# A change to a kernel

A Trainium2 kernel in Tile. Each change is traced through the code before it is run; then its result is given, and at the end why.

## The inputs

From the reference program:

~~~python
D_MODEL = 1024
BATCH = 1
SEQ = 256
DEPTH = 2
N_META = 16
CHUNK = 64
PAD_FRONT = (-N_META) % CHUNK
BRANCH_WIDTH = 512
N_BRANCH = 4
D_FF = 4 * D_MODEL
NORM_EPS = 1e-6
RET_HEADS = 4
RET_DK = 64
RET_DV = 128
RET_ROPE_BASE = 10000.0
S5_GROUP = 16
S5_GROUPS = BRANCH_WIDTH // S5_GROUP
S5_STATE = 64
SSD_HEADDIM = 64
SSD_HEADS = BRANCH_WIDTH // SSD_HEADDIM
SSD_GROUPS = 2
SSD_STATE = 128
SSD_CONV = 4
SSD_CONV_DIM = BRANCH_WIDTH + 2 * SSD_GROUPS * SSD_STATE
HG_HEADS = 4
HG_DK = BRANCH_WIDTH // HG_HEADS
HG_DV = BRANCH_WIDTH // HG_HEADS
IN_SIZES = (RET_HEADS * RET_DK, RET_HEADS * RET_DK, RET_HEADS * RET_DV, RET_HEADS * RET_DV,
            BRANCH_WIDTH,
            BRANCH_WIDTH, SSD_CONV_DIM, SSD_HEADS,
            HG_HEADS * HG_DK, HG_HEADS * HG_DK, HG_HEADS * HG_DV, HG_HEADS * HG_DV,
            N_BRANCH * D_MODEL)
IN_DIM = sum(IN_SIZES)
kernel_name = 'hybrid_ret_s5_ssd_hgrn2_trunk'
_first_inputs = setup_inputs
~~~

The reference program's inputs, by name, type and shape:

~~~text
x: float32 [1, 256, 1024]
meta_tokens: float32 [16, 1024]
w_in: float32 [2, 1024, 9736]
w_branch: float32 [2, 4, 512, 1024]
w_out: float32 [2, 1024, 1024]
norm_pre_mix: float32 [2, 1024]
norm_post_mix: float32 [2, 1024]
norm_pre_mlp: float32 [2, 1024]
norm_post_mlp: float32 [2, 1024]
w_up: float32 [2, 1024, 4096]
w_down: float32 [2, 4096, 1024]
ret_gn_w: float32 [2, 512]
s5_lam_re: float32 [2, 32, 64]
s5_lam_im: float32 [2, 32, 64]
s5_b_re: float32 [2, 32, 64, 16]
s5_b_im: float32 [2, 32, 64, 16]
s5_c_re: float32 [2, 32, 16, 64]
s5_c_im: float32 [2, 32, 16, 64]
s5_d: float32 [2, 512]
s5_log_step: float32 [2, 32]
s5_glu_w: float32 [2, 512, 1024]
s5_glu_b: float32 [2, 1024]
ssd_conv_w: float32 [2, 4, 1024]
ssd_conv_b: float32 [2, 1024]
ssd_dt_bias: float32 [2, 8]
ssd_a_log: float32 [2, 8]
ssd_d: float32 [2, 8]
ssd_norm_w: float32 [2, 512]
hgrn_lb: float32 [2, 512]
hgrn_norm_w: float32 [2, 512]
~~~

## The kernel

This version passes the check below. Parts that the changes do not touch are left out, as marked.

~~~python
from contextlib import ExitStack, nullcontext
import numpy as np
import concourse.bass as bass
import concourse.tile as tile
from concourse import mybir
from concourse._compat import with_exitstack
F32 = mybir.dt.float32
F32R = mybir.dt.float32r
I32 = mybir.dt.int32
AF = mybir.ActivationFunctionType
ALU = mybir.AluOpType
PSUM = bass.MemoryType.PSUM
D = 1024
DEPTH = 2
NMETA = 16
T = 272
NX = 256
EPS = 1e-6
CH = 64
O_RQ, O_RK, O_RV, O_RG = 0, 256, 512, 1024
O_S5, O_SZ, O_XBC, O_DT = 1536, 2048, 2560, 3584
O_HQ, O_HF, O_HI, O_HG = 3592, 4104, 4616, 5128
O_GATE = 5640
B_S5, B_HG, B_SSD, B_RET = 1, 3, 2, 0
def chunk_order():
    order = []
    for l in range(DEPTH):
        def win(off, n):
            return [("in", l, off + 128 * i) for i in range(n)]
        def gates(n):
            return win(O_GATE + n * D, 8)
        def branch(n):
            return [("br", l, n, m) for m in range(0, 8, 2)]
        order += win(O_HF, 4) + win(O_HQ, 4) + win(O_HI, 4) + win(O_XBC, 8) + win(O_S5, 4) + win(O_HG, 4)
        order += gates(B_HG) + win(O_SZ, 4) + branch(B_HG) + gates(B_SSD)
        order += win(O_RQ, 2) + win(O_RK, 2) + win(O_RV, 4) + branch(B_SSD) + win(O_RG, 4) + gates(B_RET)
        order += gates(B_S5) + [("glu", l, i) for i in range(4)] + branch(B_RET) + branch(B_S5)
        order += [("out", l, m) for m in range(8)]
        order += [("up", l, m) for m in range(32)]
        order += [("dn", l, m, c) for m in range(8) for c in range(4)]
    return order
ORDER = chunk_order()
GRP = 1
PARAMS = {}
# ... lines 45 to 50 left out
NPAR = _n
CONSTS = {}
# ... lines 53 to 57 left out
NCONST = _n
SSDC = {"inde": (0, 384), "indo": (384, 384), "rm": (768, 272), "rst": (1040, 272)}
NSSDC = 1312
NST, NHI, NLO = 3, 3, 2
PD, PS = 1500, 400
HN, FP = 3000, 3000
RES_DVE, RES_END = 6, 6
RES_PE = ("mb", "mb", "mc")
STORE = ((3, 5), (6, 8), (5, 6))
HOLD = 2
OK = 4
HL, EH = (2, 3), (3, 4)
AK, WARM = 5, 14
LH, LO, LU = (2,), (2,), (2,)
ENG = mybir.EngineType
LEVELS = (0, 1, 2, 4, 8, 16, 32)
def shape_constants():
    f = np.float32
    p = np.arange(128)
    c = np.zeros((128, NCONST), f)
    def put(name, a):
        o, w = CONSTS[name]
        c[:, o:o + w] = a
# ... lines 81 to 128 left out
def layout(inp):
# ... lines 130 to 158 left out
    def put(l, name, v):
        o, n = PARAMS[name]
        par[l, :, o:o + n] = v
    def cols(v):
        return v.reshape(-1, 128).T
    for l in range(DEPTH):
# ... lines 165 to 175 left out
        put(l, "s5d", np.tile(a["s5_d"][l].reshape(16, 32), (1, 4)).T)
        put(l, "lb0", cols(a["hgrn_lb"][0]))
        put(l, "lb1", cols(a["hgrn_lb"][1]))
    bc = np.zeros((DEPTH, 2, 64, 4, 4, 4, 2, 16), np.float32)
    for i, nm in enumerate(("s5_b_re", "s5_b_im", "s5_c_re", "s5_c_im")):
        v = a[nm].reshape(DEPTH, 4, 4, 2, *a[nm].shape[2:])
        v = v.transpose(0, 3, 4, 1, 2, 5) if i < 2 else v.transpose(0, 3, 5, 1, 2, 4)
# ... lines 183 to 192 left out
EXP_C = (1.9875691500e-4, 1.3981999507e-3, 8.3334519073e-3, 4.1665795894e-2, 1.6666665459e-1, 5.0000001201e-1)
MAGIC = 12582912.0
PIO2 = (1.5703125, 4.83751296997e-4, 7.54978995489e-8)
SIN_C = (-1.9515295891e-4, 8.3321608736e-3, -1.6666654611e-1)
COS_C = (2.443315711809948e-5, -1.388731625493765e-3, 4.166664568298827e-2)
GELU_A, GELU_B = 0.7978845608028654, 0.044715
class Net:
    def __init__(self, ctx, tc, io, dbg=None):
        self.tc, self.nc, self.io, self.dbg = tc, tc.nc, io, dbg or {}
        nc = self.nc
        pool = lambda n, b=1, **k: ctx.enter_context(tc.tile_pool(name=n, bufs=b, **k))
        self.cp = pool("cp")
        self.wp = pool("wp")
        self.xp = pool("xp")
        self.tp = pool("tp")
        self.sp = pool("sp")
        self.pg = pool("pg", 3, space=PSUM)
        self.pm = pool("pm", 2, space=PSUM)
        self.uid = 0
        self.h = self.cp.tile([128, 8, T], F32, name="h")
        self.cst = self.cp.tile([128, NCONST], F32, name="cst")
        self.par = self.cp.tile([128, DEPTH, NPAR], F32, name="par")
        self.lvl = self.cp.tile([128, len(LEVELS), 128], mybir.dt.uint8, name="lvl")
        hv = io["h"].rearrange("p (k t) -> p k t", k=8)
        with tc.high_priority(offset=30000):
            nc.sync.dma_start(out=self.par, in_=io["par"])
        with tc.high_priority(offset=10000):
            for k in range(0, 8, 2):
                nc.sync.dma_start(out=self.h[:, k:k + 2], in_=hv[:, k:k + 2])
        self.wi = 0
        self.wq = []
        self.hold = {}
    def slot(self, k, shape, dt=F32):
        self.uid += 1
        return self.tp.tile(shape, dt, tag=f"S{k}", bufs=1, name=f"S{k}_{self.uid}")
    def s5t(self, tag):
        self.uid += 1
        return self.xp.tile([128, 1088], F32, tag=tag, bufs=1, name=f"{tag}_{self.uid}")
    def load_after(self, out, in_, dep):
        self.nc.gpsimd.tensor_copy(out[(slice(None),) + (slice(0, 1),) * (len(out.shape) - 1)],
                                   dep[(slice(None),) + (slice(0, 1),) * (len(out.shape) - 1)])
        self.nc.scalar.dma_start(out=out, in_=in_)
    def t1(self, shape, dt=F32, tag="T1", bufs=6):
        self.uid += 1
        return self.sp.tile(shape, dt, tag=tag, bufs=bufs, name=f"{tag}_{self.uid}")
    def bank(self, tag="ma"):
        self.uid += 1
        return self.pm.tile([128, 512], F32, tag=tag, bufs={"ma": 2, "mb": 2, "mc": 1}[tag], name=f"{tag}_{self.uid}")
    def gbank(self):
        self.uid += 1
        return self.pg.tile([128, 512], F32, tag="g", name=f"g_{self.uid}")
    def c(self, name):
        o, w = CONSTS[name]
        return self.cst[:, o:o + w]
    def p(self, l, name, i=None):
        o, w = PARAMS[name]
        return self.par[:, l, o:o + w] if i is None else self.par[:, l, o + i:o + i + 1]
    def dump(self, name, ap):
        if name in self.dbg:
            self.nc.sync.dma_start(out=self.dbg[name], in_=ap)
    def behind(self, *key):
        return self.tc.issue_after(self.hold[key].ins) if key in self.hold else nullcontext()
    def chunk(self, *want):
        nc = self.nc
        assert ORDER[self.wi] == want, (ORDER[self.wi], want)
        if not self.wq:
            with self.tc.high_priority(offset=PD if self.wi else 20000):
                g = self.wi // GRP
                if g == 6:
                    lv = self.slot(7, [128, len(LEVELS), 128], I32)
                    nc.sync.dma_start(out=lv, in_=self.io["lvl"].rearrange("p (l s) -> p l s", l=len(LEVELS)))
                    nc.gpsimd.tensor_copy(self.lvl, lv)
                st = self.wp.tile([128, 1024], F32, tag="wst", bufs=NST, name=f"wst{g}")
                nc.sync.dma_start(out=st, in_=self.io["w"][g])
                self.wq = [st]
        st = self.wq.pop(0)
        with self.tc.high_priority(offset=PS):
            hi = self.wp.tile([128, 1024], F32R, tag="whi", bufs=NHI, name=f"whi{self.wi}")
            lo = self.wp.tile([128, 1024], F32R, tag="wlo", bufs=NLO, name=f"wlo{self.wi}")
            with self.behind(self.wi, 0):
                a = nc.scalar.activation(hi, st, AF.Copy)
            with self.behind(self.wi, 1):
                nc.vector.tensor_tensor(out=lo, in0=st, in1=hi.bitcast(F32), op=ALU.subtract)
            if self.wi == 0:
                self.begin = a
        self.wi += 1
        return hi, lo
    def gemm(self, out, w, wk, x, xk, n, start=True, stop=True, after=None, late=False):
        hi, lo = w
        at = x if callable(x) else lambda k: (x[0][:, k, x[2]], x[1][:, k, x[2]])
        for k in range(n):
            a = hi[:, (wk + k) * 128:(wk + k + 1) * 128]
            b = lo[:, (wk + k) * 128:(wk + k + 1) * 128]
            r, s = at(xk + k)
            st, en = start and k == 0, stop and k == n - 1
            with self.tc.issue_after(after[1].ins) if after and k == after[0] else nullcontext():
                self.nc.tensor.matmul(out, lhsT=a, rhs=r, start=st, stop=False)
            self.nc.tensor.matmul(out, lhsT=a, rhs=s, start=False, stop=False)
            if not late:
                end = self.nc.tensor.matmul(out, lhsT=b, rhs=r, start=False, stop=en)
        if late:
            for k in range(n):
                end = self.nc.tensor.matmul(out, lhsT=lo[:, (wk + k) * 128:(wk + k + 1) * 128], rhs=at(xk + k)[0],
                                            start=False, stop=stop and k == n - 1)
        return end
    def proj(self, l, off, x, n=T, late=False, after=None):
        ps = self.gbank()[:, :n]
        self.gemm(ps, self.chunk("in", l, off), 0, x, 0, 8, late=late, after=after)
        return ps
    def split(self, src, hi, lo, scale=1.0):
        nc = self.nc
        nc.scalar.activation(hi, src, AF.Copy, scale=scale)
        if scale == 1.0:
            nc.vector.tensor_tensor(out=lo, in0=src, in1=hi.bitcast(F32), op=ALU.subtract)
        else:
            nc.vector.scalar_tensor_tensor(out=lo, in0=src, scalar=scale, in1=hi.bitcast(F32), op0=ALU.mult,
                                           op1=ALU.subtract)
    def rsqrt(self, ps, n, r, eps=True, table=None):
        a = self.nc.scalar.activation(r, ps, AF.Ln, scale=1.0 / n, bias=self.eps if eps else 0.0)
        if table:
            with self.tc.issue_after(a.ins):
                self.tables(table)
        self.act = self.nc.scalar.activation(r, r, AF.Exp, scale=-0.5)
    def tables(self, name):
        self.tc.keep_in_program_order(self.nc.scalar.preload_act_table_set(name))
    def xhl(self, l, nm):
        return (self.xp.tile([128, 8, T], F32R, tag="xh", name=f"xh_{nm}{l}"),
                self.xp.tile([128, 8, T], F32R, tag="xl", name=f"xl_{nm}{l}"))
    def run(self):
        nc = self.nc
        self.eps = self.cp.tile([128, 1], F32, name="eps")
        nc.vector.memset(self.eps, EPS)
        nc.scalar.preload_act_table_set("natural_log")
        self.kpad = [self.cp.tile([128, 2, 384], F32, name=f"kpad{i}") for i in range(2)]
        self.onesr = self.cp.tile([128, 128], F32R, name="onesr")
        self.vpad = [self.cp.tile([128, 512], F32, name=f"vpad{i}") for i in range(2)]
# ... lines 329 to 332 left out
        z, ps = self.kpad[0][:, 0, T:384], self.bank("mc")[0:384 - T, 0:384 - T]
        for _ in range(WARM):
            nc.tensor.matmul(ps, lhsT=z, rhs=z, start=True, stop=True)
        for l in range(DEPTH):
            self.layer(l)
    def layer(self, l):
        nc = self.nc
        last = l == DEPTH - 1
        t0 = NMETA if last else 0
        N = T - t0
        full, sl = slice(0, T), slice(t0, T)
        h = self.h
        if l == 0:
            with self.tc.high_priority(offset=1440):
                nc.sync.dma_start(out=self.cst, in_=self.io["cst"])
            self.pre = self.pre_tiles(0, "npre", full, False)
            with self.tc.high_priority(offset=3000):
                for k in range(8):
                    for f in self.pre[2]:
                        f(k)
            self.hold.update({(2, 0): self.sq, (1, 1): self.add, (2, 1): self.add})
        nh, nl, _, ps = self.pre
        ps = ps()
        xh, xl = self.xhl(l, "u")
        r = self.t1([128, T], tag="rs", bufs=2)
        with self.tc.high_priority(offset=3000):
            self.rsqrt(ps, D, r, table="exp_and_others" if l == 0 else None)
            if l:
                self.tables("exp_and_others")
            if EH[l]:
                self.hold[self.wi + EH[l], 0] = self.act
        def norm():
            for k in range(8):
                u = self.t1([128, T], tag="sq", bufs=3)
                nc.vector.scalar_tensor_tensor(out=u, in0=h[:, k], scalar=self.p(l, "npre", k), in1=r, op0=ALU.mult,
                                               op1=ALU.mult)
                self.split(u, xh[:, k], xl[:, k])
        u_raw = lambda k: (nh(k), nl(k))
        u_all, u_sl = (xh, xl, full), (xh, xl, sl)
        hg = self.hgrn_in(l, u_raw, r, norm, t0)
        if l == 0:
            self.scalars()
        yhg = self.hgrn(l, hg)
        ysd = self.ssd(l, self.ssd_in(l, u_all))
        if l == 0:
            self.s5_params()
        s5y = self.s5(l, self.s5_in(l, u_all))
        g = self.gate_silu(l, O_HG, u_sl, N, 5)
        yhg = self.finish(l, "hg", yhg, self.hf(l, "hgn"), g, sl)
        G = self.gates(l, B_HG, u_sl, N, (3, 4))
        z = self.gate_silu(l, O_SZ, u_sl, N, 1)
        self.acc = self.xp.tile([128, 8, T], F32, tag="big", name=f"acc{l}")
        self.merge(l, B_HG, yhg, G, sl, True)
        ysd = self.ssd_fin(l, ysd, z, sl)
        if not last:
            idle, self.ahead = self.s5_prep(l + 1, 0)
        G = self.gates(l, B_SSD, u_sl, N, (10, 12))
        rt = self.ret_in(l, u_all, t0)
        self.merge(l, B_SSD, ysd, G, sl, False)
        yr = self.ret(l, rt)
        yr = self.finish(l, "ret", yr, self.hf(l, "gnw"), self.gate_silu(l, O_RG, u_sl, N, 5), sl)
        G = self.gates(l, B_RET, u_sl, N, (3, 4))
        G5 = self.gates(l, B_S5, u_sl, N, (10, 12))
        s5y = self.glu(l, s5y, (8, 2), sl)
        self.merge(l, B_RET, yr, G, sl, False)
        self.merge(l, B_S5, s5y, G5, sl, False)
        mh, ml = self.xhl(l, "m")
        for k in range(8):
            self.split(self.acc[:, k, sl], mh[:, k, sl], ml[:, k, sl], scale=0.5)
        first = []
        def project(m, ps):
            first.append(self.gemm(ps, self.chunk("out", l, m), 0, (mh, ml, sl), 0, 8,
                                   after=(OK, first[0]) if m == 1 else None, late=m in LO))
        mw, ps = self.sums_of(l, "npost", N, project)
        nh, nl, fs, ps2 = self.pre_tiles(l, "npm", sl, True)
        self.residual(mw, ps, sl, fs)
        if not last:
            self.fill(idle[0])
        ps = ps2()
        e4, e2 = (self.t1([128, T], tag=t, bufs=b)[:, :N] for t, b in (("e4", 1), ("tmp", 4)))
# ... lines 413 to 415 left out
        for m in range(32):
            ps = self.gbank()[:, :N]
            self.gemm(ps, self.chunk("up", l, m), 0, lambda k: (nh(k), nl(k)), 0, 8, late=m in LU)
            if m % 4 == 0:
                i = m // 2
                hid.append(tuple(self.slot(k, [128, 4, T], F32R) if k < 15 else
                                 self.xp.tile([128, 4, T], F32R, tag="yh", name=f"hid{l}") for k in (i, i + 1)))
# ... lines 423 to 425 left out
            nc.gpsimd.tensor_tensor(out=q, in0=a, in1=a, op=ALU.mult)
            self.split(q, hid[-1][0][:, m % 4, :N], hid[-1][1][:, m % 4, :N])
        def down(m, ps):
            for c in range(4):
                w = self.chunk("dn", l, m, c)
                for i in range(2):
                    a, b = hid[2 * c + i]
                    self.gemm(ps, w, 4 * i, (a, b, slice(0, N)), 0, 4, start=(c == 0 and i == 0),
                              stop=(c == 3 and i == 1))
        dw, ps = self.sums_of(l, "npom", N, down, e4)
        if last:
            fs = None
        else:
            self.pre = self.pre_tiles(l + 1, "npre", full, False)
            fs = self.pre[2]
        self.residual(dw, ps, sl, fs, eps=False)
        if not last:
            self.fill(idle[1])
    def pre_tiles(self, l, wname, sl, big):
# ... lines 445 to 452 left out
        acc, last, seen = self.t1([128, T], tag="ssq", bufs=2)[:, :n], {}, []
        def hi(k):
            nc.scalar.activation(nh(k), self.h[:, k, sl], AF.Copy, scale=self.p(l, wname, k))
        def sq(k):
            last["q"] = q = self.t1([128, T], tag="sq", bufs=3)[:, :n] if seen else acc
            self.sq = nc.scalar.activation(q, self.h[:, k, sl], AF.Square)
            if 0 < len(seen) < 7:
                e = nc.gpsimd if l or big else nc.vector
                self.add = e.tensor_tensor(out=acc, in0=acc, in1=q, op=ALU.add)
            seen.append(k)
        def lo(k):
            nc.vector.scalar_tensor_tensor(out=nl(k), in0=self.h[:, k, sl], scalar=self.p(l, wname, k),
                                           in1=nh(k).bitcast(F32), op0=ALU.mult, op1=ALU.subtract)
        def sums():
            ps = self.bank("ma")[:, :n]
            with self.tc.high_priority(offset=3000):
                nc.tensor.matmul(ps, lhsT=self.c("ones"), rhs=acc, start=True, stop=False)
                self.ones = nc.tensor.matmul(ps, lhsT=self.c("ones"), rhs=last["q"], start=False, stop=True)
            return ps
        return nh, nl, (hi, sq, lo), sums
    def sums_of(self, l, wname, N, mm, extra=None):
        nc = self.nc
        big = self.xp.tile([128, 8, T], F32, tag="big", name=f"big_{wname}{l}")
# ... lines 476 to 495 left out
    def fill(self, f):
        with self.tc.high_priority(offset=FP):
            f(self.tc.issue_after(self.ones.ins), self.tc.issue_after(self.act.ins))
    def residual(self, mw, ps, sl, fs, eps=True):
        nc = self.nc
        r = self.t1([128, T], tag="rs", bufs=2)[:, :sl.stop - sl.start]
        out = self.io["out"].rearrange("p (k t) -> p k t", k=8)
        def mul(e, k):
            e.tensor_tensor(out=mw[:, k], in0=mw[:, k], in1=r, op=ALU.mult)
        def add(e, k):
            e.tensor_tensor(out=self.h[:, k, sl], in0=self.h[:, k, sl], in1=mw[:, k], op=ALU.add)
# ... lines 507 to 542 left out
    def store(self, out, mw, sl, m, n):
        d = self.nc.sync.dma_start(out=out[:, 0:m], in_=mw[:, 0:m])
        for a, b in STORE:
            with self.tc.issue_after(d.ins):
                d = self.nc.sync.dma_start(out=out[:, a:b], in_=self.h[:, a:b, sl])
    def gates(self, l, n, u, N, gs):
        G = [self.slot(k, [128, 4, T]) for k in gs]
        for m in range(8):
            ps = self.proj(l, O_GATE + n * D + m * 128, u, N)
            self.nc.scalar.activation(G[m // 4][:, m % 4, :N], ps, AF.Tanh, scale=0.5)
        return G
    def merge(self, l, n, y, G, sl, first):
        nc = self.nc
        N = sl.stop - sl.start
        for m in range(8):
            g = G[m // 4][:, m % 4, :N]
            if m % 2 == 0:
                w = self.chunk("br", l, n, m)
            ps = self.gbank()[:, :N]
            self.gemm(ps, w, 4 * (m % 2), (y[0], y[1], sl), 0, 4)
            a = self.acc[:, m, sl]
            if first:
                nc.vector.scalar_tensor_tensor(out=a, in0=g, scalar=1.0, in1=ps, op0=ALU.add, op1=ALU.mult)
            else:
                t = self.t1([128, T], tag="tmp", bufs=4)[:, :N]
                nc.vector.scalar_tensor_tensor(out=t, in0=g, scalar=1.0, in1=ps, op0=ALU.add, op1=ALU.mult)
                nc.gpsimd.tensor_tensor(out=a, in0=a, in1=t, op=ALU.add)
    def gate_silu(self, l, off, u, N, k):
        nc = self.nc
        g = self.slot(k, [128, 4, T])[:, :, :N]
        for i in range(4):
            ps = self.proj(l, off + 128 * i, u, N)
            nc.scalar.activation(g[:, i], ps, AF.Tanh, scale=0.5)
            nc.vector.scalar_tensor_tensor(out=g[:, i], in0=g[:, i], scalar=1.0, in1=ps, op0=ALU.add, op1=ALU.mult)
        return g
    def ypair(self, l, nm):
        return (self.xp.tile([128, 4, T], F32R, tag="yh", bufs=1, name=f"yh_{nm}{l}"),
                self.xp.tile([128, 4, T], F32R, tag="yl", bufs=1, name=f"yl_{nm}{l}"))
    def turn(self, out, x, rhs=None):
        if rhs is None:
            self.nc.tensor.transpose(out, x, self.c("ident"))
        else:
            self.nc.tensor.matmul(out, lhsT=x, rhs=rhs, start=True, stop=True)
    def tokens(self, fm, rhs, dst01, dst2, tag="ma"):
        nc = self.nc
        ps = self.bank(tag).rearrange("p (s e) -> p s e", s=4)
        for s in range(2):
            self.turn(ps[:, s], fm[:, 128 * s:128 * s + 128], rhs)
        self.turn(ps[0:16, 2], fm[:, 256:272], rhs)
        nc.scalar.activation(dst01, ps[:, 0:2], AF.Copy)
        nc.scalar.activation(dst2, ps[0:16, 2], AF.Copy)
    def scores(self, *many, rows=128):
        nc = self.nc
        for s, (c0, q0) in enumerate(((0, 0), (272, 128), (416, 256))):
            for ps, k, q, base in many:
                b = slice(base, base + rows)
                nc.tensor.matmul(ps[:, c0:c0 + T - q0], lhsT=k[b, 128 * s:128 * s + 128], rhs=q[b, q0:T], start=True,
                                 stop=True)
    def attend(self, *many):
        nc = self.nc
        for s, (t, p0) in enumerate(((0, 0), (128, 272), (256, 416))):
            for out, v01, v2, P in many:
                nc.tensor.matmul(out[:, t:T], lhsT=v01[s] if s < 2 else v2, rhs=P[:, p0:p0 + T - t], start=s == 0,
                                 stop=s == 2)
    def total(self, ps, x):
        hi, lo = (self.t1([128, T], F32R, tag=t, bufs=b) for t, b in (("tmp", 4), ("sq", 3)))
        self.split(x, hi, lo)
        self.nc.tensor.matmul(ps, lhsT=self.onesr, rhs=hi, start=True, stop=False)
        self.nc.tensor.matmul(ps, lhsT=self.onesr, rhs=lo, start=False, stop=True)
    def headnorms(self, y, sq, r):
        nc = self.nc
        for hd in range(4):
            ps = self.bank()[:, :T]
            self.total(ps, sq[hd])
            a = nc.scalar.activation(r[:, hd], ps, AF.Copy)
        self.rsqrts([r[:, 0:2], r[:, 2:4]], 128, a)
        nc.vector.tensor_tensor(out=y, in0=y, in1=r, op=ALU.mult)
    def rsqrts(self, rs, n, after):
        sc = self.nc.scalar
        with self.tc.high_priority(offset=HN):
            for name, f, kw in (("natural_log", AF.Ln, dict(scale=1.0 / n, bias=self.eps)),
                                ("exp_and_others", AF.Exp, dict(scale=-0.5))):
                with self.tc.issue_after(after.ins):
                    t = sc.preload_act_table_set(name)
                with self.tc.issue_after(t.ins):
                    for r in rs:
                        after = sc.activation(r, r, f, **kw)
    def finish(self, l, nm, y, w, gate, sl):
        nc = self.nc
        yh, yl = self.ypair(l, nm)
        for i in range(4):
            yi = y[:, i, sl]
            nc.vector.scalar_tensor_tensor(out=yi, in0=yi, scalar=w[:, i:i + 1], in1=gate[:, i], op0=ALU.mult,
                                           op1=ALU.mult)
            self.split(yi, yh[:, i, sl], yl[:, i, sl])
        self.dump(f"y_{nm}h_{l}", yh.bitcast(F32))
        self.dump(f"y_{nm}l_{l}", yl.bitcast(F32))
        return yh, yl
    def hf(self, l, name):
        o, w = PARAMS[name]
        o -= PARAMS["gnw"][0]
        return self.half[:, l, o:o + w]
    def scalars(self):
# ... lines 646 to 649 left out
        self.half = self.cp.tile([128, DEPTH, n], F32, name="half")
        v.tensor_scalar(out=self.half, in0=self.par[:, :, o:o + n], scalar1=0.5, scalar2=None, op0=ALU.mult)
        e = self.cp.tile([128, 24], F32, name="lbt")
# ... lines 653 to 667 left out
        self.stp = self.cp.tile([128, DEPTH, 17], F32, name="stp")
        o = PARAMS["ls"][0]
        self.exp_acc(self.stp, self.par[:, :, o:o + 17], [DEPTH, 17])
    def exp_acc(self, out, src, shape):
# ... lines 672 to 674 left out
        w = self.sp.tile([128, 5, 34], F32, tag="ex", bufs=1, name=f"ex{self.uid}")
# ... lines 676 to 690 left out
    def s5_params(self):
        nc = self.nc
        v, g = nc.vector, nc.gpsimd
        DD = [128, DEPTH, 16]
# ... lines 695 to 699 left out
        def tt(o, a, b, op):
            g.tensor_tensor(out=o, in0=a, in1=b, op=op)
        def ts(o, a, s1, op0, s2=None, op1=None):
            if op1 is None:
                g.tensor_scalar(out=o, in0=a, scalar1=s1, scalar2=None, op0=op0)
            else:
                g.tensor_scalar(out=o, in0=a, scalar1=s1, scalar2=s2, op0=op0, op1=op1)
# ... lines 707 to 712 left out
        k, r, z, sn, cs = new(), new(), new(), new(), new()
# ... lines 714 to 757 left out
        pw = self.cp.tile([128, 2, 5, DEPTH, 16], F32, name="s5p")
# ... lines 759 to 762 left out
        def cmul(oR, oI, aR, aI, bR, bI):
            tt(oR, aR, bR, ALU.mult)
            tt(d, aI, bI, ALU.mult)
            tt(oR, oR, d, ALU.subtract)
            tt(oI, aR, bI, ALU.mult)
            tt(d, aI, bR, ALU.mult)
            tt(oI, oI, d, ALU.add)
        P = lambda i: (pw[:, 0, i], pw[:, 1, i])
# ... lines 771 to 775 left out
        c5 = self.cp.tile([128, 2, 4, DEPTH, 16], F32, name="s5c")
# ... lines 777 to 797 left out
        self.eb = self.cp.tile([128, 2, DEPTH, 16, 8], F32, name="s5eb")
        self.ea = self.cp.tile([128, 2, DEPTH, 16, 9], F32, name="s5ea")
# ... lines 800 to 824 left out
        m4 = self.cp.tile([128, DEPTH, 16], F32, name="s5m")
# ... lines 826 to 828 left out
    def s5_table(self, l, b, slot):
# ... lines 830 to 832 left out
        E = [slot[:, 288 * i:288 * i + 288].rearrange("p (q a b) -> p q a b", q=4, a=9) for i in range(2)]
        tm = slot[:, 576:864].rearrange("p (q a b) -> p q a b", q=4, a=9)
        A = [self.ea[:, r, l, pr].unsqueeze(3).to_broadcast(sh) for r in range(2)]
        B = [self.eb[:, r, l, pr].unsqueeze(2).to_broadcast(sh) for r in range(2)]
# ... lines 837 to 843 left out
    def s5_prep(self, l, b, after=None):
        nc = self.nc
        v, g = nc.vector, nc.gpsimd
        pr = slice(4 * b, 4 * b + 4)
        raw = self.s5t("s5a")
        with self.tc.issue_after(after.ins) if after else nullcontext():
            nc.scalar.dma_start(out=raw[:, 0:512], in_=self.io["bc"][l][:, 512 * b:512 * b + 512])
        R4 = raw[:, 0:512].rearrange("p (a q x) -> p a q x", a=4, q=4)
        def outer(e, f, x, out, tmp, r):
            n = f.shape[2]
            sh = [128, 4, n, 32]
            F = [f[:, i, :, l, pr].rearrange("p n q -> p q n").unsqueeze(3).to_broadcast(sh) for i in range(2)]
            X = [x[:, i].unsqueeze(2).to_broadcast(sh) for i in range(2)]
            e.tensor_tensor(out=out, in0=X[r], in1=F[0], op=ALU.mult)
            e.tensor_tensor(out=tmp, in0=X[1 - r], in1=F[1], op=ALU.mult)
            e.tensor_tensor(out=out, in0=out, in1=tmp, op=ALU.add if r else ALU.subtract)
        view = lambda a: a.rearrange("p (q n x) -> p q n x", q=4, n=4)
        bs = self.s5t("s5g")[:, 0:1024].rearrange("p (r q n x) -> p r q n x", r=2, q=4, n=4)
        for r in range(2):
            outer(v, self.c5, R4[:, 0:2], bs[:, r], view(raw[:, 512:1024]), r)
        slot = [self.s5t(t) for t in ("s5b", "s5c", "s5d")]
        tab = self.s5t("s5e")
        tab2 = slot[2][:, 0:512]
        E = self.s5_table(l, b, tab)
        cx = [c[:, 0:640].rearrange("p (q n x) -> p q n x", q=4, n=5) for c in slot[:2]]
        outer(v, self.pw[:, :, 1:5], R4[:, 2:4], cx[0][:, :, 1:5], view(raw[:, 512:1024]), 0)
        outer(g, self.pw[:, :, 1:5], R4[:, 2:4], cx[1][:, :, 1:5], view(tab2), 1)
        for r in range(2):
            nc.scalar.activation(cx[r][:, :, 0], R4[:, 2 + r], AF.Copy)
        st = slot[2][:, 512:1064].rearrange("p (r q c) -> p r q c", r=2, q=4)
        z = [slot[i][:, o:o + 272].rearrange("p (q c) -> p q c", q=4) for i, o in ((0, 640), (1, 768))]
        ki = slot[2][:, 0:512].rearrange("p (q s x) -> p q s x", q=4, s=4)
        bi = self.s5t("s5f")[:, 0:1024].rearrange("p (r q x) -> p r q x", r=2, q=4)
        nb = slot[1][:, 640:768].rearrange("p (q x) -> p q x", q=4)
        nc.scalar.activation(nb, bs[:, 1, :, 3], AF.Copy, scale=-1.0)
        def kd(pe=nullcontext(), act=nullcontext()):
            kp = self.bank("mc")[0:32].rearrange("p (q d x) -> p q d x", q=4, d=4)
            with pe:
                for q in range(4):
                    nc.tensor.matmul(kp[:, q], lhsT=bs[:, 0, q, 3], rhs=cx[0][:, q, 0:4], start=True, stop=False)
                    nc.tensor.matmul(kp[:, q], lhsT=nb[:, q], rhs=cx[1][:, q, 0:4], start=False, stop=True)
            for s in range(1, 4):
                g.memset(ki[32 * s:32 * s + 32, :, 0:s], 0.0)
            with act:
                for s in range(4):
                    nc.scalar.activation(ki[32 * s:32 * s + 32, :, s:4], kp[:, :, 0:4 - s], AF.Copy)
        def bt(pe=nullcontext(), act=nullcontext()):
            tp = [self.bank("mb").rearrange("p (q x) -> p q x", q=4) for r in range(2)]
            with pe:
                for r in range(2):
                    for q in range(4):
                        self.turn(tp[r][:, q], bs[:, r, q].rearrange("p s x -> p (s x)"))
            with act:
                for r in range(2):
                    nc.scalar.activation(bi[:, r], tp[r], AF.Copy)
        return (kd, bt), (bi, ki, cx, E, st, z)
    def s5_in(self, l, u):
        nc = self.nc
        uf = self.early[:, 0:4].rearrange("p a (c s) -> p a c s", s=4)
        for i in range(4):
            ps = self.proj(l, O_S5 + 128 * i, u)
            nc.scalar.activation(uf[:, i], ps.rearrange("p (c s) -> p c s", s=4), AF.Copy)
        W = self.slot(9, [128, 4, 4, 68])
        for q in range(4):
            for s in range(4):
                o, i = W[32 * s:32 * s + 32, :, q, :], uf[32 * q:32 * q + 32, :, :, s]
                if q % 2:
                    nc.vector.tensor_copy(o, i)
                else:
                    nc.scalar.activation(o, i, AF.Copy)
        return W.rearrange("p a q c -> p (a q) c")
    def s5(self, l, W):
        nc = self.nc
        yf = self.slot(6, [128, 2, 68, 4])
        for b in range(4):
            Y = self.cmy[:, 2:4].rearrange("p a (q c) -> p (a q) c", q=4)
            if l and b == 0:
                prep = self.ahead
            else:
                fs, prep = self.s5_prep(l, b, self.decay if l and b == 1 else self.begin)
                for f in fs:
                    f()
            self.s5_run(l, b, W, prep, Y[:, 4 * (b % 2):4 * (b % 2) + 4])
            if b == 1:
                for i, ps in enumerate(self.s5_out(Y)):
                    nc.scalar.activation(yf[:, i], ps, AF.Copy)
        gh, gl = self.slot(9, [128, 4, T], F32R), self.slot(7, [128, 4, T], F32R)
        cs = lambda a: a.rearrange("p (c s) -> p c s", s=4)
        for i in range(2):
            self.split(yf[:, i], cs(gh[:, i]), cs(gl[:, i]))
        for i, ps in enumerate(self.s5_out(Y)):
            self.split(ps, cs(gh[:, 2 + i]), cs(gl[:, 2 + i]))
        return gh, gl
    def s5_run(self, l, b, W, prep, Y):
        nc = self.nc
        v, g = nc.vector, nc.gpsimd
        bi, ki, cx, E, st, z = prep
        pr = slice(4 * b, 4 * b + 4)
        V = []
        for r in range(2):
            vp = self.bank("mb")[:, :T].rearrange("p (q c) -> p q c", q=4)
            for q in range(4):
                nc.tensor.matmul(vp[:, q], lhsT=bi[:, r, q], rhs=W[:, 4 * b + q], start=True, stop=True)
            V.append(vp)
        eR, eI = E
        ta = self.slot(7, [128, 4, 4, 68])
        a1, a2, a3, a4 = (ta[:, i] for i in range(4))
        v.tensor_tensor(out=a1, in0=V[0], in1=eR, op=ALU.mult)
        v.tensor_tensor(out=a2, in0=V[1], in1=eI, op=ALU.mult)
        v.tensor_tensor(out=a3, in0=V[1], in1=eR, op=ALU.mult)
        v.tensor_tensor(out=a4, in0=V[0], in1=eI, op=ALU.mult)
        g.tensor_tensor(out=a1, in0=a1, in1=a2, op=ALU.add)
        v.tensor_tensor(out=a3, in0=a3, in1=a4, op=ALU.subtract)
        m4 = a2
        g.tensor_scalar(out=m4, in0=self.m4[:, l, pr].unsqueeze(2).to_broadcast([128, 4, 68]), scalar1=1.0, scalar2=None,
                        op0=ALU.mult)
        g.memset(m4[:, :, 0:1], 0.0)
        fl = lambda a: a.rearrange("p q c -> p (q c)")
        for zz, aa in zip(z, (a1, a3)):
            v.tensor_tensor_scan(out=fl(zz), data0=fl(m4), data1=fl(aa), initial=0.0, op0=ALU.mult, op1=ALU.add)
        g.memset(st[:, :, :, 0:1], 0.0)
        sR, sI = st[:, 0, :, 1:69], st[:, 1, :, 1:69]
        g.tensor_tensor(out=a1, in0=z[0], in1=eR, op=ALU.mult)
        v.tensor_tensor(out=a2, in0=z[1], in1=eI, op=ALU.mult)
        v.tensor_tensor(out=sR, in0=a1, in1=a2, op=ALU.subtract)
        g.tensor_tensor(out=a3, in0=z[0], in1=eI, op=ALU.mult)
        v.tensor_tensor(out=a4, in0=z[1], in1=eR, op=ALU.mult)
        v.scalar_tensor_tensor(out=sI, in0=a3, scalar=-1.0, in1=a4, op0=ALU.mult, op1=ALU.subtract)
        du = a1
        g.tensor_tensor(out=du, in0=W[:, pr], in1=self.p(l, "s5d")[:, pr].unsqueeze(2).to_broadcast([128, 4, 68]),
                        op=ALU.mult)
        yp = self.bank("mb")[:, :T].rearrange("p (q c) -> p q c", q=4)
        for q in range(4):
            nc.tensor.matmul(yp[:, q], lhsT=ki[:, q].rearrange("p s x -> p (s x)"), rhs=W[:, 4 * b + q],
                             start=True, stop=False)
            for r in range(2):
                nc.tensor.matmul(yp[:, q], lhsT=cx[r][:, q, 1:5].rearrange("p s x -> p (s x)"),
                                 rhs=st[:, r, q, 0:68], start=False, stop=(r == 1))
        v.tensor_tensor(out=Y, in0=yp, in1=du, op=ALU.add)
    def s5_out(self, Y):
        nc = self.nc
        Y = Y.rearrange("p q c -> p (q c)")
        nc.scalar.activation(Y, Y, AF.Gelu_apprx_tanh)
        G = Y.rearrange("p (a q c) -> p a q c", a=2, q=4)
        out = []
        for a in range(2):
            ps = self.bank("mb")[:, :T].rearrange("p (s c) -> p s c", s=4)
            for s in range(4):
                for q in range(4):
                    nc.tensor.matmul(ps[32 * q:32 * q + 32, s], lhsT=self.c("ident")[:, 32 * s:32 * s + 32],
                                     rhs=G[:, a, q], start=True, stop=True)
            out.append(ps.rearrange("p s c -> p c s"))
        return out
    def glu(self, l, x, ks, sl):
        nc = self.nc
        N = sl.stop - sl.start
        yh, yl = (self.slot(k, [128, 4, T], F32R) for k in ks)
        t = self.slot(6, [128, 4, T])[:, :, :N]
        hb = self.hf(l, "glub")
        for m in range(4):
            w = self.chunk("glu", l, m)
            pa, pb = self.gbank()[:, :N], self.gbank()[:, :N]
            self.gemm(pa, w, 0, (*x, sl), 0, 4)
            self.gemm(pb, w, 4, (*x, sl), 0, 4)
            a, th = t[:, 2 * (m % 2)], t[:, 2 * (m % 2) + 1]
            nc.scalar.activation(a, pa, AF.Identity, scale=0.5, bias=hb[:, m:m + 1])
            nc.scalar.activation(th, pb, AF.Tanh, scale=0.5, bias=hb[:, 4 + m:5 + m])
            nc.vector.scalar_tensor_tensor(out=a, in0=th, scalar=1.0, in1=a, op0=ALU.add, op1=ALU.mult)
            self.split(a, yh[:, m, sl], yl[:, m, sl])
        self.dump(f"y_s5h_{l}", yh.bitcast(F32))
        self.dump(f"y_s5l_{l}", yl.bitcast(F32))
        return yh, yl
    def hgrn_in(self, l, raw, r, norm, t0):
        nc = self.nc
        v, g = nc.vector, nc.gpsimd
        F = self.slot(0, [128, 4, T])
        kgs, qs, qgs = (self.slot(k, [128, 4, T]) for k in (1, 2, 3))
        KG, Q, QG = ([a[:, 0:2], a[:, 2:4]] for a in (kgs, qs, qgs))
        y = self.slot(8, [128, 4, T])
        for i in range(4):
            second = l == 0 and i == 1
            ps = self.proj(l, O_HF + 128 * i, raw, late=i in LH or second, after=(AK, self.ones) if second else None)
            f = F[:, i]
# ... lines 1027 to 1051 left out
    def hgrn(self, l, hg):
# ... lines 1053 to 1058 left out
        slot, at = self.slot(5, [128, 1088]), 0
# ... lines 1060 to 1068 left out
        PP = [self.slot(6 + hp, [128, 2, 432]) for hp in range(2)]
# ... lines 1070 to 1151 left out
    def ssd_in(self, l, u):
        nc = self.nc
        v, g = nc.vector, nc.gpsimd
        self.early = self.xp.tile([128, 8, T], F32, tag="big", name=f"early{l}")
        wd = self.sp.tile([128, 8, 8], F32, tag="wd", bufs=1, name=f"wd{l}")
        with self.tc.issue_after(self.begin.ins):
            nc.scalar.dma_start(out=wd, in_=self.io["wdt"][l].rearrange("p (k h) -> p k h", k=8))
        wdh = self.wp.tile([128, 1024], F32R, tag="whi", bufs=NHI, name=f"wdh{l}")
        wdl = self.wp.tile([128, 1024], F32R, tag="wlo", bufs=NLO, name=f"wdl{l}")
# ... lines 1161 to 1164 left out
        ps = self.gbank()[:, :T]
        self.gemm(ps, (wdh, wdl), 0, u, 0, 8)
        dtb = self.p(l, "dtb")
        s1 = self.xp.tile([128, 4, T], F32, tag="yh", name=f"dts{l}")
# ... lines 1169 to 1171 left out
        nc.scalar.activation(ab, ps, AF.Abs, bias=dtb)
        nc.scalar.activation(dt, ps, AF.Relu, bias=dtb)
# ... lines 1174 to 1179 left out
        sca, slot = self.slot(9, [128, 2, 384]), self.xp.tile([128, 1088], F32, tag="yl", name=f"dtc{l}")
# ... lines 1181 to 1188 left out
        LR = self.slot(12, [128, 1088], F32R)
        L = [LR[:, 384 * i:384 * i + 384] for i in range(2)]
        R = LR[:, 768:768 + T]
# ... lines 1192 to 1202 left out
        dk = self.sp.tile([128, 3, 8], F32, tag="dk", bufs=1, name=f"dk{l}")
        tp = self.bank("mb").rearrange("p (s h r) -> p s h r", s=4, h=8)
# ... lines 1205 to 1211 left out
        self.cmy = self.slot(11, [128, 4, T])
# ... lines 1213 to 1236 left out
    def ssd(self, l, sd):
        nc = self.nc
        v, g = nc.vector, nc.gpsimd
        L, R, xs, bm, cm, v01, v2 = sd
        yt = self.slot(0, [128, 4, T])
        sm = self.early[:, 4:8].rearrange("p a t -> p (a t)")[:, 0:864].rearrange("p (g c) -> p g c", g=2)
        for gr in range(2):
            ps = self.bank("mb")[:, :432]
            self.scores((ps, bm[:, gr], cm[:, gr], 0))
            v.tensor_tensor(out=sm[:, gr], in0=ps, in1=self.c("m432"), op=ALU.mult)
        for gr in range(2):
            mts = (2 * gr, 2 * gr + 1)
            EE = [self.slot(13 + mt % 2, [128, 2, 432]) for mt in mts]
            for hh in range(2):
                sg = [self.bank("mb")[:, :432] for _ in mts]
                self.scores(*[(p, L[hh], R, 32 * mt) for p, mt in zip(sg, mts)], rows=32)
                for p, ee in zip(sg, EE):
                    E = ee[:, hh]
                    nc.scalar.activation(E, p, AF.Relu, scale=-1.0)
                    self.decay = nc.scalar.activation(E, E, AF.Exp, scale=-1.0)
                    g.tensor_tensor(out=E, in0=E, in1=sm[:, gr], op=ALU.mult)
            for ee, mt in zip(EE, mts):
                yp = self.bank("mb")[:, :T]
                self.attend(*[(yp[64 * hh:64 * hh + 64], [v01[:, s, 2 * mt + hh] for s in range(2)], v2[:, 2 * mt + hh],
                               ee[:, hh]) for hh in range(2)])
                v.scalar_tensor_tensor(out=yt[:, mt], in0=xs[:, mt], scalar=self.hf(l, "sd")[:, mt:mt + 1], in1=yp,
                                       op0=ALU.mult, op1=ALU.add)
        return yt
    def ssd_fin(self, l, yt, z, sl):
        nc = self.nc
        v, g = nc.vector, nc.gpsimd
        yh, yl = self.ypair(l, "ssd")
        N = sl.stop - sl.start
        r, sq = (self.slot(k, [128, 4, T])[:, :, :N] for k in (13, 14))
        for gr in range(2):
            for tl in range(2):
                mt = 2 * gr + tl
                y = yt[:, mt, sl]
                v.tensor_tensor(out=y, in0=y, in1=z[:, mt], op=ALU.mult)
                nc.scalar.activation(sq[:, mt], y, AF.Square)
            g.tensor_tensor(out=sq[:, 2 * gr], in0=sq[:, 2 * gr], in1=sq[:, 2 * gr + 1], op=ALU.add)
            ps = self.bank("ma")[:, :N]
            nc.tensor.matmul(ps, lhsT=self.c("ones"), rhs=sq[:, 2 * gr], start=True, stop=True)
            a = nc.scalar.activation(r[:, gr], ps, AF.Copy)
        self.rsqrts([r[:, 0], r[:, 1]], 256, a)
        for mt in range(4):
            y = yt[:, mt, sl]
            v.scalar_tensor_tensor(out=y, in0=y, scalar=self.p(l, "ssdn", mt), in1=r[:, mt // 2], op0=ALU.mult,
                                   op1=ALU.mult)
            self.split(y, yh[:, mt, sl], yl[:, mt, sl])
        self.dump(f"y_ssdh_{l}", yh.bitcast(F32))
        self.dump(f"y_ssdl_{l}", yl.bitcast(F32))
        return yh, yl
    def ret_in(self, l, u, t0):
        nc = self.nc
        g = nc.gpsimd
        qk = self.slot(1, [128, 4, T])
        if t0:
            g.memset(qk[:, 0:2, 0:t0], 0.0)
        for i in range(4):
            a = t0 if i < 2 else 0
            ps = self.proj(l, (O_RQ, O_RQ + 128, O_RK, O_RK + 128)[i], (u[0], u[1], slice(a, T)), T - a)
            nc.scalar.activation(qk[:, i, a:T], ps, AF.Copy)
        rot = [self.slot(k, [128, 4, T]) for k in (8, 2)]
        for i in range(2):
            self.load_after(rot[i], self.io["rot"].rearrange("p (c k t) -> p c k t", c=2, k=4)[:, i], qk[:, 0:1, 0:1])
        sw = self.slot(13, [128, 4, T])
        qf, k = self.slot(14, [128, 4, T]), self.kpad[1]
        q = qf[:, 0:2]
        for i in range(4):
            ps = self.bank()[:, :T]
            nc.tensor.matmul(ps, lhsT=self.c("swap"), rhs=qk[:, i], start=True, stop=True)
            nc.vector.tensor_tensor(out=sw[:, i], in0=ps, in1=rot[1][:, i], op=ALU.mult)
            g.tensor_tensor(out=qk[:, i], in0=qk[:, i], in1=rot[0][:, i], op=ALU.mult)
            g.tensor_tensor(out=q[:, i] if i < 2 else k[:, i - 2, 0:T], in0=qk[:, i], in1=sw[:, i], op=ALU.add)
        v01, v2 = self.slot(0, [128, 2, 4, 128]), self.vpad[0].rearrange("p (i e) -> p i e", i=4)
        for i in range(4):
            ps = self.proj(l, O_RV + 128 * i, u)
            fm = qf[:, 2 + i % 2]
            nc.scalar.activation(fm, ps, AF.Copy)
            self.tokens(fm, self.c("cen"), v01[:, :, i], v2[0:16, i])
        return q, k, v01, v2
    def ret(self, l, rt):
        nc = self.nc
        q, k, v01, v2 = rt
        y = self.slot(13, [128, 4, T])
        PP = [self.slot(k, [128, 2, 432]) for k in (8, 2)]
        sq, r = self.slot(11, [128, 4, T]), self.slot(1, [128, 4, T])
        for pair in range(2):
            ps = [self.bank()[:, :432] for _ in range(2)]
            self.scores(*[(p, k[:, pair], q[:, pair], 64 * i) for i, p in enumerate(ps)], rows=64)
            for i, p in enumerate(ps):
                nc.vector.tensor_tensor(out=PP[pair][:, i], in0=p, in1=self.c("m432"), op=ALU.mult)
            for i in range(2):
                hd = 2 * pair + i
                yp = self.bank("mb")[:, :T]
                self.attend((yp, [v01[:, s, hd] for s in range(2)], v2[:, hd], PP[pair][:, i]))
                nc.scalar.activation(sq[:, hd], yp, AF.Square)
                nc.scalar.activation(y[:, hd], yp, AF.Copy)
        self.headnorms(y, [sq[:, hd] for hd in range(4)], r)
        return y
@with_exitstack
def trunk(ctx, tc, io, dbg=None):
    Net(ctx, tc, io, dbg).run()
def kernel(**inputs):
    import concourse.bacc as _bacc
    from concourse.bass_utils import run_bass_kernel_spmd as _run
    nc = _bacc.Bacc("TRN2", target_bir_lowering=False, num_devices=1)
    arrays = {f"in_{k}": v for k, v in layout(inputs).items()}
    io = {k[3:]: nc.dram_tensor(k, v.shape, mybir.dt.from_np(v.dtype), kind="ExternalInput").ap()
          for k, v in arrays.items()}
    io["out"] = nc.dram_tensor("out_0", (128, 8 * NX), F32, kind="ExternalOutput").ap()
    with tile.TileContext(nc, schedule_with_timeline_sim=True) as tc:
        trunk(tc, io)
    r = _run(nc, [arrays], core_ids=[0])
# ... lines 1352 to 1354 left out
~~~

## The check

Each version is built for the chip and then run in the instruction-level simulator with its race detector on. The run must end, and the outputs must be finite and agree with the reference within bounds. A version can fail by a data race, a semaphore race, a deadlock, NaN or inf, wrong values, a read of memory that it has not written, or a refusal by the build. The simulator fills memory that was never written with NaN and refuses most reads of bytes that still belong to an earlier tile. Tile gives a tile its slot at its first write; tiles of one tag take their slots in the order in which the code first writes them, while other ready work may be reordered; a deadlock over slots is found when the kernel is built.

## Change 1, to the kernel above

~~~diff
--- before.py
+++ after.py
@@ -68,6 +68,7 @@
 OK = 4
 HL, EH = (2, 3), (3, 4)
 AK, WARM = 5, 14
+S5_AT = (0, 3, 5, 8), 10
 LH, LO, LU = (2,), (2,), (2,)
 ENG = mybir.EngineType
 LEVELS = (0, 1, 2, 4, 8, 16, 32)
@@ -222,6 +223,8 @@
         self.wi = 0
         self.wq = []
         self.hold = {}
+        self.stages = []
+        self.last = None
     def slot(self, k, shape, dt=F32):
         self.uid += 1
         return self.tp.tile(shape, dt, tag=f"S{k}", bufs=1, name=f"S{k}_{self.uid}")
@@ -255,6 +258,8 @@
     def chunk(self, *want):
         nc = self.nc
         assert ORDER[self.wi] == want, (ORDER[self.wi], want)
+        while self.stages and self.stages[0][0] <= self.wi:
+            self.stages.pop(0)[1]()
         if not self.wq:
             with self.tc.high_priority(offset=PD if self.wi else 20000):
                 g = self.wi // GRP
@@ -294,6 +299,7 @@
             for k in range(n):
                 end = self.nc.tensor.matmul(out, lhsT=lo[:, (wk + k) * 128:(wk + k + 1) * 128], rhs=at(xk + k)[0],
                                             start=False, stop=stop and k == n - 1)
+        self.last = end
         return end
     def proj(self, l, off, x, n=T, late=False, after=None):
         ps = self.gbank()[:, :n]
@@ -376,7 +382,7 @@
         ysd = self.ssd(l, self.ssd_in(l, u_all))
         if l == 0:
             self.s5_params()
-        s5y = self.s5(l, self.s5_in(l, u_all))
+        self.s5(l, self.s5_in(l, u_all))
         g = self.gate_silu(l, O_HG, u_sl, N, 5)
         yhg = self.finish(l, "hg", yhg, self.hf(l, "hgn"), g, sl)
         G = self.gates(l, B_HG, u_sl, N, (3, 4))
@@ -393,7 +399,8 @@
         yr = self.finish(l, "ret", yr, self.hf(l, "gnw"), self.gate_silu(l, O_RG, u_sl, N, 5), sl)
         G = self.gates(l, B_RET, u_sl, N, (3, 4))
         G5 = self.gates(l, B_S5, u_sl, N, (10, 12))
-        s5y = self.glu(l, s5y, (8, 2), sl)
+        assert not self.stages
+        s5y = self.glu(l, self.s5_end(), (8, 2), sl)
         self.merge(l, B_RET, yr, G, sl, False)
         self.merge(l, B_S5, s5y, G5, sl, False)
         mh, ml = self.xhl(l, "m")
@@ -915,25 +922,36 @@
     def s5(self, l, W):
         nc = self.nc
         yf = self.slot(6, [128, 2, 68, 4])
-        for b in range(4):
-            Y = self.cmy[:, 2:4].rearrange("p a (q c) -> p (a q) c", q=4)
+        Y = self.cmy[:, 2:4].rearrange("p a (q c) -> p (a q) c", q=4)
+        now = {}
+        def prep(b):
             if l and b == 0:
-                prep = self.ahead
+                now["fs"], now["prep"] = (), self.ahead
             else:
-                fs, prep = self.s5_prep(l, b, self.decay if l and b == 1 else self.begin)
-                for f in fs:
-                    f()
-            self.s5_run(l, b, W, prep, Y[:, 4 * (b % 2):4 * (b % 2) + 4])
+                now["fs"], now["prep"] = self.s5_prep(l, b, self.decay if l and b == 1 else self.begin)
+        def products(b):
+            for f in now["fs"]:
+                f(self.tc.issue_after(self.last.ins))
+        def states(b):
+            now["run"] = self.s5_run(l, b, W, now["prep"], Y[:, 4 * (b % 2):4 * (b % 2) + 4])
+            next(now["run"])
+        def outputs(b):
+            next(now["run"])
             if b == 1:
                 for i, ps in enumerate(self.s5_out(Y)):
                     nc.scalar.activation(yf[:, i], ps, AF.Copy)
-        gh, gl = self.slot(9, [128, 4, T], F32R), self.slot(7, [128, 4, T], F32R)
-        cs = lambda a: a.rearrange("p (c s) -> p c s", s=4)
-        for i in range(2):
-            self.split(yf[:, i], cs(gh[:, i]), cs(gl[:, i]))
-        for i, ps in enumerate(self.s5_out(Y)):
-            self.split(ps, cs(gh[:, 2 + i]), cs(gl[:, 2 + i]))
-        return gh, gl
+        def end():
+            gh, gl = self.slot(9, [128, 4, T], F32R), self.slot(7, [128, 4, T], F32R)
+            cs = lambda a: a.rearrange("p (c s) -> p c s", s=4)
+            for i in range(2):
+                self.split(yf[:, i], cs(gh[:, i]), cs(gl[:, i]))
+            for i, ps in enumerate(self.s5_out(Y)):
+                self.split(ps, cs(gh[:, 2 + i]), cs(gl[:, 2 + i]))
+            return gh, gl
+        self.s5_end = end
+        for b in range(4):
+            for at, f in zip(S5_AT[0], (prep, products, states, outputs)):
+                self.stages.append((self.wi + b * S5_AT[1] + at, lambda f=f, b=b: f(b)))
     def s5_run(self, l, b, W, prep, Y):
         nc = self.nc
         v, g = nc.vector, nc.gpsimd
@@ -943,7 +961,8 @@
         for r in range(2):
             vp = self.bank("mb")[:, :T].rearrange("p (q c) -> p q c", q=4)
             for q in range(4):
-                nc.tensor.matmul(vp[:, q], lhsT=bi[:, r, q], rhs=W[:, 4 * b + q], start=True, stop=True)
+                with self.tc.issue_after(self.last.ins):
+                    nc.tensor.matmul(vp[:, q], lhsT=bi[:, r, q], rhs=W[:, 4 * b + q], start=True, stop=True)
             V.append(vp)
         eR, eI = E
         ta = self.slot(7, [128, 4, 4, 68])
@@ -972,14 +991,17 @@
         du = a1
         g.tensor_tensor(out=du, in0=W[:, pr], in1=self.p(l, "s5d")[:, pr].unsqueeze(2).to_broadcast([128, 4, 68]),
                         op=ALU.mult)
+        yield
         yp = self.bank("mb")[:, :T].rearrange("p (q c) -> p q c", q=4)
         for q in range(4):
-            nc.tensor.matmul(yp[:, q], lhsT=ki[:, q].rearrange("p s x -> p (s x)"), rhs=W[:, 4 * b + q],
-                             start=True, stop=False)
+            with self.tc.issue_after(self.last.ins):
+                nc.tensor.matmul(yp[:, q], lhsT=ki[:, q].rearrange("p s x -> p (s x)"), rhs=W[:, 4 * b + q],
+                                 start=True, stop=False)
             for r in range(2):
                 nc.tensor.matmul(yp[:, q], lhsT=cx[r][:, q, 1:5].rearrange("p s x -> p (s x)"),
                                  rhs=st[:, r, q, 0:68], start=False, stop=(r == 1))
         v.tensor_tensor(out=Y, in0=yp, in1=du, op=ALU.add)
+        yield
     def s5_out(self, Y):
         nc = self.nc
         Y = Y.rearrange("p q c -> p (q c)")
@@ -1321,7 +1343,7 @@
         q, k, v01, v2 = rt
         y = self.slot(13, [128, 4, T])
         PP = [self.slot(k, [128, 2, 432]) for k in (8, 2)]
-        sq, r = self.slot(11, [128, 4, T]), self.slot(1, [128, 4, T])
+        sq, r = self.slot(4, [128, 4, T]), self.slot(1, [128, 4, T])
         for pair in range(2):
             ps = [self.bank()[:, :432] for _ in range(2)]
             self.scores(*[(p, k[:, pair], q[:, pair], 64 * i) for i, p in enumerate(ps)], rows=64)
~~~

### Trace

1. The diff, hunk by hunk.
- `S5_AT = (0, 3, 5, 8), 10`: stage offsets and block stride, counted in weight chunks.
- `self.stages = []`, `self.last = None`: Python state.
- `chunk` pops and traces every due stage before its `wst`/`whi`/`wlo` tiles.
- `gemm` records its last matmul in `self.last`.
- `layer`: `s5` only queues; `s5_end()` is traced just before `glu`.
- `s5`: split into `prep`, `products`, `states`, `outputs`, `end`. Touches tags s5a to s5g, S6 (`yf`), S7 (`ta`, `gl`), S9 (`W`, `gh`), S11 (`Y` in `cmy`), PSUM `mb` (2 bufs), `mc` (1 buf).
- `s5_run`: a generator with two `yield`s, and `issue_after(self.last.ins)` on some matmuls.
- `ret`: `sq` moves from S11 to S4.

2. Chunk positions. Let W0 be `self.wi` when `s5` is called, just after the four `O_S5` chunks. From `chunk_order`, relative to W0: `O_HG` 0-3, HG gates 4-11, `O_SZ` 12-15, HG branch 16-19, SSD gates 20-27, RQ and RK 28-31, RV 32-35, SSD branch 36-39, RG 40-43, RET gates 44-51, S5 gates 52-59, glu 60-63. The stages, as (prep, products, states, outputs): b=0 at 0, 3, 5, 8; b=1 at 10, 13, 15, 18; b=2 at 20, 23, 25, 28; b=3 at 30, 33, 35, 38. The list is ascending, so popping the head works. The last stage fires at 38, so `assert not self.stages` holds at 60.

3. The look-ahead call. In `layer`, between `ssd_fin` and the SSD gates:
`if not last: idle, self.ahead = self.s5_prep(l + 1, 0)`.
With DEPTH = 2 this runs in layer 0, after chunk 19 and before chunk 20. In the old order all four blocks of layer 0 were traced before it. Now blocks 0 and 1 precede it, and blocks 2 and 3 follow it, starting with `prep(2)` at the first `proj` of `gates(l, B_SSD, ...)`.

4. Does that order fit the tags? `s5t` allocates with `bufs=1`, so each tag has one slot. The look-ahead call writes at once:
- `bs` (s5g) through `outer(v, self.c5, ...)`;
- s5b and s5c through `outer(v, self.pw...)`, `outer(g, ...)` and `activation(cx[r][:, :, 0], ...)`;
- s5d through `view(tab2)` as the scratch of the GpSimd `outer`;
- `raw` (s5a) by DMA.

Call these tiles A. Their last accessors lie late. `kd` and `bt` read `bs`, `cx`, `nb` in `self.fill(idle[0])` after the first `residual` and `self.fill(idle[1])` after the second. `s5_run` of layer 1, block 0, reads `cx`, `z`, `st`, `ki` through `self.ahead`, together with layer 1's `W`.

5. Block 2 of layer 0 then calls `self.s5t("s5g")`, `"s5b"`, `"s5c"`, `"s5d"` again; call these B. Tiles of one tag are first written in code order, so A takes each slot before B, and B's first write waits for A's release. The chain for s5b:
- B's `outer(v, self.pw..., cx[0]...)` waits for the release of A's s5b.
- That release waits for layer 1's `matmul(yp[:, q], lhsT=cx[r][:, q, 1:5]..., rhs=st[...])`.
- That group also reads `W` of layer 1, which comes from projections of `h` after layer 0's residuals.
- Those need `merge(l, B_S5, s5y, ...)`, which needs `glu`, which needs `s5_end()`.
- `s5_end()` calls `s5_out(Y)`, which reads the `Y` written by `outputs(2)` and `outputs(3)`, and `outputs(2)` reads B's `cx`.

The cycle closes through data edges, the code order of first writes and one slot alone. A shorter one runs through s5g: `fill(idle[0])` traces `kd` reading A's `bs` and copies into `ki` under `issue_after(self.act.ins)`, the `rsqrt` that follows the `out` projections, downstream of B again. No reordering by Tile removes the s5b cycle, because the one-slot tag goes to A before B, in code order, and A's release waits for B. Tag s5f does not join it: A's `bi` is first written in `bt`, after blocks 2 and 3. The body of `s5_table` is partly left out, so s5e is not counted.

6. Does any printed line move the look-ahead or give it other tags? The diff leaves `self.s5_prep(l + 1, 0)` in place, and `s5t` is unchanged. `prep` takes `self.ahead` only under `if l and b == 0`, so blocks 2 and 3 of layer 0 do allocate anew. The suspicion stands.

7. `products`: `f(self.tc.issue_after(self.last.ins))` builds a fresh context per call and fills `pe`; `act` keeps its default. `self.last` is set by earlier `gemm` calls, so `.ins` exists. The edges point back in trace order to a TensorE matmul, which adds no cycle of its own.

8. Generator count: `states` runs to the first `yield`, `outputs` to the second, so no `StopIteration`. `du = a1` sits in S7's `ta` across the gap; the next S7 tile is the `ta` of block b+1, two stages after `outputs(b)`, for example 15 against 8.

9. Slots held longer.
- S9: `W` is last read at 38, and `gh` comes at 60. No printed code between them takes slot 9.
- S11: `Y` lives until `end()`. The old `sq` in `ret` would have clashed; it is now S4. The HG gate tile in S4 is last read in the merge at 16-19. `sq` is written after 39 and consumed by `headnorms`, and the RET gates take S4 at 48 for m = 4. Written by `Square` for every `hd` before `total` reads it.
- S6: `yf` is written at 18 and read in `end()`; `glu` takes S6 for `t` afterwards.
- `outputs(1)` reads `Y` at 18, before `outputs(2)` rewrites `Y[:, 0:4]` at 28, on one tile with tracked dependencies.

10. PSUM. `states` takes two `mb` banks and reads them in the four multiplies before it yields; `yp` is taken and read within `outputs`. No bank is held across a stage gap. `ssd_fin` and `ret_in` use `ma`, and `ret` uses `mb` only after 39. `kd` opens and closes each `q` group before the next `start=True`, as before.

11. Space: no new tag and no larger tile; `[128, 4, T]` in S4 matches the gate tiles at 4352 bytes per partition. The parts left out of `hgrn`, `ssd_in`, `s5_table` and `residual` are not relied on.

12. Weighing. The only fault found is the slot cycle of steps 4 and 5. It is certain on every schedule, since the look-ahead tiles of layer 1 occupy one-slot tags that blocks 2 and 3 of layer 0 need before layer 0 can finish. It is met while the kernel is built, ahead of any simulated value or race. The forecast is a deadlock over the s5 slots, found by the build.

Verdict before the run: it deadlocks (chance of passing: 3 in 100).

### Result

The version deadlocked.

~~~text
DeadlockException: Deadlock detected!
Tile s5e_221_2801 (needed by I-2802, InstTensorTensor from kernel.py::844) is waiting for a slot of tag 's5e' of pool 'xp' (bufs=1); all of that tag's slots are held by s5e_211_2769.
Tile s5d_220_2800 (needed by I-3027, InstMemset from kernel.py::983) is waiting for a slot of tag 's5d' of pool 'xp' (bufs=1); all of that tag's slots are held by s5d_210_2768.
Tile s5a_241_3210 (needed by I-3211, InstDMACopy from kernel.py::857) is waiting for a slot of tag 's5a' of pool 'xp' (bufs=1); all of that tag's slots are held by s5a_216_2789.
Tile S9_339_4457 (needed by I-4459, InstActivation from kernel.py::310) is waiting for a slot of tag 'S9' of pool 'tp' (bufs=1); all of that tag's slots are held by S9_142_1789.
Tile s5c_219_2799 (needed by I-2811, InstTensorTensor from kernel.py::864) is waiting for a slot of tag 's5c' of pool 'xp' (bufs=1); all of that tag's slots are held by s5c_209_2767.
Tile s5b_218_2798 (needed by I-2814, InstActivation from kernel.py::879) is waiting for a slot of tag 's5b' of pool 'xp' (bufs=1); all of that tag's slots are held by s5b_208_2766.
Tile s5g_217_2791 (needed by I-2792, InstTensorTensor from kernel.py::864) is waiting for a slot of tag 's5g' of pool 'xp' (bufs=1); all of that tag's slots are held by s5g_207_2759.
Tile g_328_4167 (needed by I-4174, InstMatmult from kernel.py::294) is waiting for a slot of tag 'g' of pool 'pg' (bufs=3); all of that tag's slots are held by g_325_4071, g_326_4103, g_327_4135.
Tile wlo77_4237 (needed by I-4239, InstTensorTensor from kernel.py::280) is waiting for a slot of tag 'wlo' of pool 'wp' (bufs=2); all of that tag's slots are held by wlo75_4171, wlo76_4205.
Tile wst80_4330 (needed by I-4331, InstDMACopy from kernel.py::271) is waiting for a slot of tag 'wst' of pool 'wp' (bufs=3); all of that tag's slots are held by wst77_4234, wst78_4266, wst79_4298.
[cut]
~~~

## Trying a fix

Step 5 found this fault: in the cut message the look-ahead tiles `s5b_208`, `s5c_209`, `s5d_210`, `s5g_207` hold the slots for which block 2's 218, 219, 220, 217 wait. `s5e_221` behind `s5e_211` joins them. The repair must trace the look-ahead after block 3's outputs and before `fill(idle[0])`.

~~~diff
--- before.py
+++ after.py
@@ -391,9 +391,9 @@
         self.merge(l, B_HG, yhg, G, sl, True)
         ysd = self.ssd_fin(l, ysd, z, sl)
-        if not last:
-            idle, self.ahead = self.s5_prep(l + 1, 0)
         G = self.gates(l, B_SSD, u_sl, N, (10, 12))
         rt = self.ret_in(l, u_all, t0)
         self.merge(l, B_SSD, ysd, G, sl, False)
+        if not last:
+            idle, self.ahead = self.s5_prep(l + 1, 0)
         yr = self.ret(l, rt)
         yr = self.finish(l, "ret", yr, self.hf(l, "gnw"), self.gate_silu(l, O_RG, u_sl, N, 5), sl)
~~~

The SSD merge takes chunks 36 to 39, so the stage due at 38 is traced before the moved call. Blocks 0 to 3 then take and release each s5 slot before layer 1's look-ahead tiles, which live on into layer 1 as in the passing kernel. No tile grows. The remaining risk is a second fault behind the deadlock, in the longer life of S9, S11 or `ta`, or in `sq` on S4; the printed uses show none. Chance of passing: 88 in 100.

The patched version passed the check.

The pass confirms that the order of the look-ahead and blocks 2 and 3 was the fault; the patched version was not run on a chip. The patch cures the fault and keeps every hunk. "must trace the look-ahead after block 3's outputs" is too strict: by the first-write rule a place after `prep(3)`, such as before `self.merge(l, B_SSD, ...)`, would serve, though no run tests it.

## Why change 1 failed

The deciding rule is Tile's, with the count from the code: a tag with `bufs=1` in `s5t` has one slot, given out in the order of first writes and released only after the last accessor. Before the change `s5` traced all four blocks ahead of the look-ahead, so each block had its slots before a tile that lives into layer 1.

On a chip. The build stops while the instructions are being ordered, so no program exists and nothing reaches a chip.

The trace in hindsight. The forecast was right. Steps 3 to 5 decided it, and the offsets of step 2 recount correctly.

A false detail, step 8: "two stages after `outputs(b)`, for example 15 against 8"; `states(b+1)` is three stages later (10, 13, 15). Step 4 also counts `raw` (s5a) among the tiles whose last accessors lie late; `raw` is used only inside `s5_prep`, and the message shows s5a already passed on to `s5a_216`.

Step 5 left s5e uncounted because `s5_table` is partly left out; the message shows s5e blocked too. Its shorter s5g cycle cited the copies into `ki`, which touch s5d and not s5g; `bs` is held by the TensorE reads in `kd` and `bt`. Those in `bt`, under `fill(idle[1])`, are issued behind a `self.ones` no earlier than the one that `ps2()` sets, which closes the cycle. `fill(idle[0])` is traced before `ps2()`, so whether `self.ones` makes the reads in `kd` close it as well rests on left-out lines. It also took `self.act` from the partly omitted `residual`, so step 11 was wrong to say that those lines are not relied on.

The patched version keeps the code of steps 7 to 11, and its pass bears them out for this check, apart from the details corrected here. No second fault showed.

To carry over. When a change defers part of a loop's tracing to later in the program, list every other allocation from that loop's tags that is now first written before the deferred ones, and count it against the tag's `bufs`. If the tiles that hold all of a tag's slots have last readers that depend on deferred work, and that work needs a slot of the same tag, as with a look-ahead for the next layer, the slots form a cycle.
